# Rescheduling of the RMS-norm statistics, activation-table preloads and the last block transposes in a two-layer encoder kernel

A Trainium2 kernel in Tile, reviewed for correctness before it was run.

## The reference

~~~python
import jax, jax.numpy as jnp
from jax import lax
import numpy as np
D_MODEL = 2048
BATCH = 1
SEQ = 256
DEPTH = 2
N_MIXERS = 2
N_ATTN_LAYERS = (DEPTH + N_MIXERS - 1) // N_MIXERS
N_RNN_LAYERS = DEPTH // N_MIXERS
GRID_W = 64
ROPE_THETA = 10000.0
HEAD_DIM = 128
N_Q_HEADS = D_MODEL // HEAD_DIM
N_KV_HEADS = 4
GQA_GROUP = N_Q_HEADS // N_KV_HEADS
Q_BLOCK = 128
ROPE_AXIS_DIM = HEAD_DIM // 2
ROPE_FREQS = ROPE_AXIS_DIM // 2
QKV_DIM = (N_Q_HEADS + 2 * N_KV_HEADS) * HEAD_DIM
D_RNN = D_MODEL
RNN_BLOCK_W = 256
RNN_BLOCKS = D_RNN // RNN_BLOCK_W
CONV_W = 4
CONV_LEFT = 2
CONV_RIGHT = CONV_W - 1 - CONV_LEFT
LRU_C = 8.0
D_FF = -(-8 * D_MODEL // (3 * 256)) * 256
EPS = 1e-6
kernel_name = "hybrid_axial_gqa_rglru_encoder"
def rms_norm(x, g):
    xf = x.astype(jnp.float32)
    y = xf * lax.rsqrt(jnp.mean(xf * xf, axis=-1, keepdims=True) + EPS)
    return (y * g.astype(jnp.float32)).astype(x.dtype)
def axial_rope_tables(seq_len):
    rows_n = seq_len // GRID_W
    freqs = ROPE_THETA ** (-jnp.arange(ROPE_FREQS, dtype=jnp.float32) / ROPE_FREQS)
    row_ang = jnp.arange(rows_n, dtype=jnp.float32)[:, None, None] * freqs
    col_ang = jnp.arange(GRID_W, dtype=jnp.float32)[None, :, None] * freqs
    shape = (rows_n, GRID_W, ROPE_FREQS)
    ang = jnp.stack([jnp.broadcast_to(row_ang, shape), jnp.broadcast_to(col_ang, shape)], axis=-2)
    ang = ang.reshape(seq_len, 2, ROPE_FREQS)
    return jnp.cos(ang), jnp.sin(ang)
def apply_axial_rope(x, cos, sin):
    xr = x.astype(jnp.float32).reshape(*x.shape[:-1], 2, 2, ROPE_FREQS)
    x1, x2 = xr[..., 0, :], xr[..., 1, :]
    c = cos[None, :, None]
    s = sin[None, :, None]
    out = jnp.stack([x1 * c - x2 * s, x2 * c + x1 * s], axis=-2)
    return out.reshape(x.shape).astype(x.dtype)
def attention_mixer(h, w_qkv, q_gain, k_gain, w_o, cos, sin):
    b, s, _ = h.shape
    qkv = h @ w_qkv
    q, k, v = jnp.split(qkv, [N_Q_HEADS * HEAD_DIM, (N_Q_HEADS + N_KV_HEADS) * HEAD_DIM], axis=-1)
    q = q.reshape(b, s, N_Q_HEADS, HEAD_DIM)
    k = k.reshape(b, s, N_KV_HEADS, HEAD_DIM)
    v = v.reshape(b, s, N_KV_HEADS, HEAD_DIM)
    q = apply_axial_rope(rms_norm(q, q_gain), cos, sin) * (HEAD_DIM ** -0.5)
    k = apply_axial_rope(rms_norm(k, k_gain), cos, sin)
    n_blocks = s // Q_BLOCK
    qb = q.reshape(b, n_blocks, Q_BLOCK, N_KV_HEADS, GQA_GROUP, HEAD_DIM).transpose(1, 0, 2, 3, 4, 5)
    def one_block(q_blk):
        sc = jnp.einsum('bqkgd,bskd->bkgqs', q_blk, k).astype(jnp.float32)
        p = jax.nn.softmax(sc, axis=-1).astype(v.dtype)
        return jnp.einsum('bkgqs,bskd->bqkgd', p, v)
    o = lax.map(one_block, qb)
    o = o.transpose(1, 0, 2, 3, 4, 5).reshape(b, s, N_Q_HEADS * HEAD_DIM)
    return o @ w_o
def depthwise_conv_centred(x, w, bias):
    y = lax.conv_general_dilated(
        x, w[:, None, :], window_strides=(1,), padding=[(CONV_LEFT, CONV_RIGHT)],
        dimension_numbers=('NWC', 'WIO', 'NWC'), feature_group_count=x.shape[-1])
    return y + bias
def block_diag_linear(x, w, bias):
    b, s, _ = x.shape
    xb = x.reshape(b, s, RNN_BLOCKS, RNN_BLOCK_W)
    return jnp.einsum('bsni,nij->bsnj', xb, w).reshape(b, s, D_RNN) + bias
def rg_lru(x, w_a, b_a, w_i, b_i, lam, reverse):
    xf = x.astype(jnp.float32)
    r = jax.nn.sigmoid(block_diag_linear(xf, w_a, b_a).astype(jnp.float32))
    i = jax.nn.sigmoid(block_diag_linear(xf, w_i, b_i).astype(jnp.float32))
    log_a = -LRU_C * r * jax.nn.softplus(-lam.astype(jnp.float32))
    a = jnp.exp(log_a)
    u = jnp.sqrt(-jnp.expm1(2.0 * log_a)) * (i * xf)
    def combine(e1, e2):
        a1, b1 = e1
        a2, b2 = e2
        return a1 * a2, a2 * b1 + b2
    _, hs = lax.associative_scan(combine, (a, u), axis=1, reverse=reverse)
    return hs
def recurrent_mixer(h, w_in, conv_w, conv_b, w_a, b_a, w_i, b_i, lam, w_out):
    xy = h @ w_in
    xb, yb = jnp.split(xy, 2, axis=-1)
    yb = jax.nn.gelu(yb, approximate=True)
    xb = depthwise_conv_centred(xb, conv_w, conv_b)
    h_fwd = rg_lru(xb, w_a[0], b_a[0], w_i[0], b_i[0], lam[0], reverse=False)
    h_bwd = rg_lru(xb, w_a[1], b_a[1], w_i[1], b_i[1], lam[1], reverse=True)
    out = (h_fwd + h_bwd).astype(h.dtype) * yb
    return out @ w_out
def swiglu(h, w_gate, w_up, w_down):
    return (jax.nn.silu(h @ w_gate) * (h @ w_up)) @ w_down
def setup_inputs(seed: int = 0) -> dict:
    key = jax.random.key(seed)
    ks = jax.random.split(key, 24)
    f32 = jnp.float32
    def nrm(k, shape, fan_in):
        return jax.random.normal(k, shape, f32) * (fan_in ** -0.5)
    def small(k, shape, scale=0.01):
        return jax.random.normal(k, shape, f32) * scale
    u = jax.random.uniform(ks[15], (N_RNN_LAYERS, 2, D_RNN), f32, minval=0.9, maxval=0.999)
    s_lam = u ** (1.0 / LRU_C)
    rnn_lambda = jnp.log(s_lam) - jnp.log1p(-s_lam)
    return {
        "x": jax.random.normal(ks[0], (BATCH, SEQ, D_MODEL), f32),
        "norm_mix": 1.0 + small(ks[1], (DEPTH, D_MODEL), 0.02),
        "norm_ffn": 1.0 + small(ks[2], (DEPTH, D_MODEL), 0.02),
        "attn_w_qkv": nrm(ks[3], (N_ATTN_LAYERS, D_MODEL, QKV_DIM), D_MODEL),
        "attn_q_gain": 1.0 + small(ks[4], (N_ATTN_LAYERS, HEAD_DIM), 0.02),
        "attn_k_gain": 1.0 + small(ks[5], (N_ATTN_LAYERS, HEAD_DIM), 0.02),
        "attn_w_o": nrm(ks[6], (N_ATTN_LAYERS, N_Q_HEADS * HEAD_DIM, D_MODEL), N_Q_HEADS * HEAD_DIM),
        "rnn_w_in": nrm(ks[7], (N_RNN_LAYERS, D_MODEL, 2 * D_RNN), D_MODEL),
        "rnn_conv_w": nrm(ks[8], (N_RNN_LAYERS, CONV_W, D_RNN), CONV_W),
        "rnn_conv_b": small(ks[9], (N_RNN_LAYERS, D_RNN)),
        "rnn_w_a": nrm(ks[10], (N_RNN_LAYERS, 2, RNN_BLOCKS, RNN_BLOCK_W, RNN_BLOCK_W), RNN_BLOCK_W),
        "rnn_b_a": small(ks[11], (N_RNN_LAYERS, 2, D_RNN)),
        "rnn_w_i": nrm(ks[12], (N_RNN_LAYERS, 2, RNN_BLOCKS, RNN_BLOCK_W, RNN_BLOCK_W), RNN_BLOCK_W),
        "rnn_b_i": small(ks[13], (N_RNN_LAYERS, 2, D_RNN)),
        "rnn_lambda": rnn_lambda,
        "rnn_w_out": nrm(ks[14], (N_RNN_LAYERS, D_RNN, D_MODEL), D_RNN),
        "ffn_w_gate": nrm(ks[16], (DEPTH, D_MODEL, D_FF), D_MODEL),
        "ffn_w_up": nrm(ks[17], (DEPTH, D_MODEL, D_FF), D_MODEL),
        "ffn_w_down": nrm(ks[18], (DEPTH, D_FF, D_MODEL), D_FF),
    }
def reference(x, norm_mix, norm_ffn, attn_w_qkv, attn_q_gain, attn_k_gain, attn_w_o,
              rnn_w_in, rnn_conv_w, rnn_conv_b, rnn_w_a, rnn_b_a, rnn_w_i, rnn_b_i,
              rnn_lambda, rnn_w_out, ffn_w_gate, ffn_w_up, ffn_w_down):
    seq_len = x.shape[1]
    cos, sin = axial_rope_tables(seq_len)
    for i in range(DEPTH):
        j = i // N_MIXERS
        h = rms_norm(x, norm_mix[i])
        if i % N_MIXERS == 0:
            mix = attention_mixer(h, attn_w_qkv[j], attn_q_gain[j], attn_k_gain[j], attn_w_o[j], cos, sin)
        else:
            mix = recurrent_mixer(h, rnn_w_in[j], rnn_conv_w[j], rnn_conv_b[j], rnn_w_a[j], rnn_b_a[j],
                                  rnn_w_i[j], rnn_b_i[j], rnn_lambda[j], rnn_w_out[j])
        x = x + mix
        x = x + swiglu(rms_norm(x, norm_ffn[i]), ffn_w_gate[i], ffn_w_up[i], ffn_w_down[i])
    return x
_drawn_inputs = setup_inputs
def setup_inputs(seed=0):
    import zlib
    import numpy as np
    out = dict(_drawn_inputs(seed))
    spreads = {}
    factors = {'norm_mix': 3.765,
     'norm_ffn': 2.669,
     'attn_q_gain': 8.0,
     'attn_k_gain': 8.0,
     'rnn_b_a': 44.938,
     'rnn_b_i': 32.626,
     'rnn_conv_b': 3.228}
    for name, (base, spread) in spreads.items():
        noise = np.random.default_rng([zlib.crc32(name.encode()), seed]).standard_normal(out[name].shape)
        drawn = base * np.exp(spread * noise) if base else spread * noise
        out[name] = __import__('jax').numpy.asarray(drawn.astype(out[name].dtype))
    for name, factor in factors.items():
        out[name] = (out[name] * factor).astype(out[name].dtype)
    return out
~~~

## The kernel before

This version passed the check below.

~~~python
from contextlib import ExitStack
from functools import partial
import numpy as np
import concourse.bacc as bacc
import concourse.bass as bass
import concourse.tile as tile
from concourse import mybir
from concourse._compat import with_exitstack
from concourse.bass_utils import run_bass_kernel_spmd
F32 = mybir.dt.float32
F32R = mybir.dt.float32r
AF = mybir.ActivationFunctionType
ALU = mybir.AluOpType
AX = mybir.AxisListType
P = 128
S = 256
D = 2048
KT = D // P
NQ = 16
NKV = 4
GROUP = NQ // NKV
NBLK = 8
DFF = 5632
PARTS = [16, 16, 12]
UNIT = 4
SEVEN = (0, 4)
HALF = 8
CHUNK = HALF * P
WIDE = 512
NW = D // WIDE
COMMON = {"nsq", "ssq", "nm", "nr", "rsq_s"}
EPS = 1e-6
LRU_C = 8.0
GRID_W = 64
WARM = 11
FIRST = 26
ONES = 22
NORM = 9
SPREAD = 22
ROTATE = (6, 10, 14, 18)
KEYS = (52, 55, 58, 61)
VALUE = 30
USUAL = (17, 22, 17, 8, 9)
LATE = ((10, 23, 15, 13, 9), (5, 15, 17, 9, 5))
GATE_BUFS = 4
WHEN = (18, 25, 32, 39, 42, 46, 50, 54, 58, 60, 62, 64, 66, 70, 74)
WHEN_LAST = (5, 9, 13, 17, 19, 20, 21, 24, 24, 25, 26, 27, 33, 39, 39)
PK = {}
_o = 0
for _n, _w in (
    ("norm_mix", 32), ("gains", 2), ("norm_ffn", 32), ("conv_w", 64), ("conv_b", 16),
    ("b_a", 32), ("b_i", 32), ("lam", 32),
):
    PK[_n] = _o
    _o += _w
PKW = _o
PK0 = 34
AXES = [64 * a + 32 * h + f for h in range(2) for a in range(2) for f in range(32)]
@with_exitstack
def trunk(ctx, tc, w, out):
    nc = tc.nc
    act, dve, pool, pe, sync = nc.scalar, nc.vector, nc.gpsimd, nc.tensor, nc.sync
    cst = ctx.enter_context(tc.tile_pool(name="cst", bufs=1))
    wp = ctx.enter_context(tc.tile_pool(name="wp", bufs=3))
    xp = ctx.enter_context(tc.tile_pool(name="xp", bufs=16))
    tp = ctx.enter_context(tc.tile_pool(name="tp", bufs=2))
    scope = [tp]
    ps_a = ctx.enter_context(tc.tile_pool(name="ps_a", bufs=4, space=bass.MemoryType.PSUM))
    ps_m = ctx.enter_context(tc.tile_pool(name="ps_m", bufs=4, space=bass.MemoryType.PSUM))
    uid = [0]
    def nm(s):
        uid[0] += 1
        return f"{s}_{uid[0]}"
    def tmp(tag, shape=(P, S), dt=F32, bufs=2):
        pl = tp if tag in COMMON else scope[-1]
        return pl.tile(list(shape), dt, tag=tag, name=nm(tag), bufs=bufs)
    newest = {}
    def follow(i, j):
        tc.add_manual_dep(
            i.ins, j.ins.name,
            mybir.DependencyInfo(mybir.DependencyClass.NoSync, mybir.DependencyReason.DATA),
            reason="order",
        )
    def load_half(src, pieces=1, then=None):
        raw = wp.tile([P, CHUNK], F32, tag="raw", name=nm("raw"), bufs=5)
        hi = wp.tile([P, CHUNK], F32R, tag="hi", name=nm("hi"), bufs=5)
        lo = wp.tile([P, CHUNK], F32R, tag="lo", name=nm("lo"), bufs=5)
        newest["load"] = sync.dma_start(out=raw.rearrange("p (a b) -> p a b", a=src.shape[1]), in_=src)
        for i in range(pieces):
            sl = slice(i * CHUNK // pieces, (i + 1) * CHUNK // pieces)
            if i == pieces - 1 and then:
                then()
            newest["cast"] = act.copy(hi[:, sl], raw[:, sl])
            dve.tensor_tensor(lo[:, sl], raw[:, sl], hi[:, sl].bitcast(F32), ALU.subtract)
        return hi, lo
    def load_seven(srcs):
        raw, hi, lo = ([wp.tile([P, 2, WIDE], dt, tag=t, name=nm(t), bufs=5) for _ in range(2)]
                       for t, dt in (("raw", F32), ("hi", F32R), ("lo", F32R)))
        for r, src in zip(raw, srcs):
            sync.dma_start(out=r, in_=src)
        sums, hs, ls = (tmp(t, (P, 4, WIDE), dt, bufs=1) for t, dt in (("ws", F32), ("wsh", F32R), ("wsl", F32R)))
        (b11, b21), (b12, b22) = ([r[:, j, :] for j in range(2)] for r in raw)
        t1, t3, t2, t4 = (sums[:, i, :] for i in range(4))
        act.copy(hi[0], raw[0])
        dve.tensor_tensor(lo[0], raw[0], hi[0][:].bitcast(F32), ALU.subtract)
        for o, x, y in ((t1, b11, b12), (t3, b12, b22), (t2, t1, b22), (t4, t2, b21)):
            dve.tensor_tensor(o, x, y, ALU.add)
        act.copy(hi[1][:, 1, :], b22)
        dve.tensor_tensor(lo[1][:, 1, :], b22, hi[1][:, 1, :].bitcast(F32), ALU.subtract)
        for i in range(2):
            sl = slice(2 * i, 2 * i + 2)
            act.copy(hs[:, sl, :], sums[:, sl, :])
            dve.tensor_tensor(ls[:, sl, :], sums[:, sl, :], hs[:, sl, :].bitcast(F32), ALU.subtract)
        got = {f"t{n}": (hs[:, i, :], ls[:, i, :]) for i, n in enumerate((1, 3, 2, 4))}
        for n, i, j in (("b11", 0, 0), ("b21", 0, 1), ("b22", 1, 1)):
            got[n] = hi[i][:, j, :], lo[i][:, j, :]
        return got
    def halves(src):
        return [src[:, a : a + HALF, :] for a in range(0, KT, HALF)]
    def pairs(src):
        return [src[c] for c in range(src.shape[0])]
    def out_order(src, late=1):
        groups = [pairs(src[g]) for g in range(NW)]
        return sum([g[:-late] for g in groups[:2]] + [g[-late:] for g in groups[:2]] + groups[2:], [])
    def ffn_order(l):
        at = np.cumsum([0] + PARTS) // UNIT
        units = []
        for i in range(at[-1]):
            both = [(w[f"w_gate{l}"][i, c], w[f"w_up{l}"][i, c]) for c in range(KT // 2)]
            units.append(sum(([b] if c in SEVEN else list(b) for c, b in enumerate(both)), []))
        seq = sum(units[: at[1]], [])
        for p in range(len(PARTS)):
            more = units[at[p + 1] : at[p + 2]] if p + 1 < len(PARTS) else []
            down = w[f"w_down{l}_{p}"]
            seq += sum(more[:1], []) + (sum(map(pairs, down), []) if more else out_order(down, UNIT // 2)) + sum(more[1:], [])
        return seq
    order = [w["w_k"][i] for i in range(2 * KT // 4)]
    order += sum((halves(w["w_qv"][h % 20]) for h in range(NQ, NQ + 20)), [])
    order += out_order(w["w_o"]) + ffn_order(0)
    for b in range(-1, NBLK):
        xin = range(2 * b + 2, 2 * b + 4) if b + 1 < NBLK else []
        yin = range(KT + 2 * b, KT + 2 * b + 2) if b >= 0 else []
        both = [halves(w["w_in"][c]) for c in (*xin, *yin)]
        order += sum(zip(*both), ()) if b < 0 else sum(both, [])
    order += out_order(w["w_out"]) + ffn_order(1)
    taken = [0]
    def half():
        n = taken[0]
        taken[0] += 1
        if n == 0:
            return load_half(order[n], 2, partial(load_x, 0, 4))
        if n < KT // 2 and n % 2 == 0:
            load_x(2 * n, 4)
        if n == KT // 2 - 2:
            load_tables()
        got = (load_seven if isinstance(order[n], tuple) else load_half)(order[n])
        if n == KT // 2 + 1:
            follow(sync.dma_start(out=x_tm, in_=w["xt"]), newest["load"])
        if n in (KT // 2 + 2, KT // 2 + 3):
            token_squares(n - KT // 2 - 2)
        return got
    def narrow():
        hi, lo = half()
        return [(hi[:, i * P : (i + 1) * P], lo[:, i * P : (i + 1) * P]) for i in range(HALF)]
    clock = [0]
    waiting = []
    def later(delay, fn):
        waiting.append((clock[0] + delay, fn))
    def step():
        clock[0] += 1
        due = [i for i, (t, _) in enumerate(waiting) if t <= clock[0]]
        if due:
            waiting.pop(due[0])[1]()
    def flush():
        while waiting:
            waiting.pop(0)[1]()
    def new_acc():
        return ps_a.tile([P, 2 * S], F32, tag="acc", name=nm("acc"))
    TURNED = ((0, 0), (0, 1), (1, 1), (1, 0))
    def blocks(acc, wt, xs, k0, total=KT):
        for i in range(0, len(wt), 2):
            last = k0 + i + 2 == total
            for n, (j, part) in enumerate(TURNED):
                k, w, stop = k0 + i + j, wt[i + j][part], last and n == 3
                if part:
                    pe.matmul(acc[:, S:], w, xs[k][:, :S], start=False, stop=stop)
                else:
                    pe.matmul(acc, w, xs[k], start=(k == 0), stop=stop)
                if n % 2:
                    step()
    def project(xs):
        acc = new_acc()
        for k0 in range(0, len(xs), HALF):
            blocks(acc, narrow(), xs, k0, len(xs))
        return acc
    def three(o, hi, lo, x, start, stop):
        pe.matmul(o, hi, x[:, :S], start=start, stop=False)
        pe.matmul(o, hi, x[:, S:], start=False, stop=False)
        pe.matmul(o, lo, x[:, :S], start=False, stop=stop)
    def project_sums(xs, n):
        banks = [new_acc() for _ in range(n)]
        for k0 in range(0, KT, HALF):
            wts = [narrow() for _ in banks]
            for i in range(0, HALF, HALF // n):
                for bank, wt in zip(banks, wts):
                    for k in range(k0 + i, k0 + i + HALF // n):
                        three(bank[:, :S], *wt[k - k0], xs[k], k == 0, k == KT - 1)
                        step()
        return [(bank[:, :S], bank[:, S:]) for bank in banks]
    def block(xs, k, a):
        return tuple(xs[k][:, s + a * P : s + (a + 1) * P] for s in (0, S))
    def product(o, x, wt, start, stop):
        (xh, xl), (wh, wl) = x, wt
        pe.matmul(o, xh, wh, start=start, stop=False)
        pe.matmul(o, xl, wh, start=False, stop=False)
        step()
        pe.matmul(o, xh, wl, start=False, stop=stop)
        step()
    def wide(accs, xs, k0, total, fresh=None):
        hi, lo = half()
        fresh = fresh or (k0 == 0, k0 == 0)
        for j in range(CHUNK // WIDE):
            k = k0 + j
            wh, wl = (t[:, j * WIDE : (j + 1) * WIDE] for t in (hi, lo))
            for a in range(2):
                product(accs[a], block(xs, k, a), (wh, wl), j == 0 and fresh[a], k == total - 1)
    def wide_project(xs, total):
        accs = [new_acc() for _ in range(2)]
        for k0 in range(0, total, 2):
            wide(accs, xs, k0, total)
        return accs
    def add_residual(g, accs, norm, store=False):
        for a in range(2):
            o = x_tm[:, a, g * WIDE : (g + 1) * WIDE]
            dve.tensor_tensor(o, o, accs[a], ALU.add)
            if store:
                sync.dma_start(out=out[:, a, g * WIDE : (g + 1) * WIDE], in_=o)
        if norm is not None:
            norm.add(g)
    def groups(xs, total, ready, between, done):
        front = [[new_acc() for _ in range(2)] for _ in range(2)]
        for accs in front:
            for k0 in range(0, ready, 2):
                wide(accs, xs, k0, total)
        between()
        for g in range(NW):
            for k0 in range(ready, total, 2) if g < 2 else ():
                wide(front[g], xs, k0, total)
            done(g, front[g] if g < 2 else wide_project(xs, total))
    def output(xs, norm, close):
        def between():
            flush()
            close()
        groups(xs, KT, KT - 2, between, partial(add_residual, norm=norm))
        norm.finish()
    def evac(acc, tag):
        t = tmp(tag, bufs=4)
        act.copy(t, acc[:, S:])
        dve.tensor_tensor(t, acc[:, :S], t, ALU.add)
        return t
    def split(dst, src):
        dve.tensor_copy(dst[:, :S], src)
        dve.tensor_tensor(dst[:, S:], src, dst[:, :S].bitcast(F32), ALU.subtract)
    x_tm = cst.tile([P, 2, D], F32, tag="x", name="x")
    ident = cst.tile([P, P], F32, tag="ident", name="ident")
    pk = cst.tile([P, PKW], F32, tag="pk", name="pk")
    at = ctx.enter_context(ExitStack())
    ap = at.enter_context(tc.tile_pool(name="ap", bufs=2))
    scope.append(ap)
    xq = [ap.tile([P, 4, S], F32, tag=f"xq{k}", name=f"xq{k}", bufs=1) for k in range(KT // 4)]
    cn = ap.tile([P, 2 * S], F32, tag="cn", name="cn", bufs=1)
    ones = cst.tile([P, P], F32, tag="ones", name="ones")
    act.dma_start(out=pk[:, :PK0], in_=w["pk"][:, :PK0])
    pool.memset(ones, 1.0)
    idle = ps_m.tile([P, P], F32, tag="pm", name=nm("pm"))
    for i in range(WARM):
        pe.matmul(idle, ones, ones, start=True, stop=True)
    rope_c, rope_s = cn[:, :S], cn[:, S:]
    def col(name, i):
        o = PK[name] + i
        return pk[:, o : o + 1]
    def turn_blocks(src, engines, own=None):
        turned = tmp("turned", (P, 2, WIDE), bufs=1)
        own = tmp("hid", (P, 2, WIDE), bufs=1) if own is None else own
        dve.transpose(turned, src)
        t = own.rearrange("p a (b c) -> p (a b) c", c=S)
        for i in range(4):
            of = turned[32 * i : 32 * i + 32].rearrange("p a (k j c) -> p k a j c", k=4, j=4)
            for j in range(4):
                to = t[32 * j : 32 * j + 32].rearrange("p k (a i c) -> p k a i c", a=2, i=4)
                eng = engines[(4 * i + j) % len(engines)]
                (eng.copy if eng is act else eng.tensor_copy)(to[:, :, :, i, :], of[:, :, :, j, :])
        return t
    class Norm:
        def __init__(self, gname, gofs):
            self.g = (gname, gofs)
            self.xs = []
            self.ss = tmp("ssq", (P, 2, NW))
            self.forms = {}
        def scale(self, src):
            k = len(self.xs)
            g = col(self.g[0], self.g[1] + k)
            t = xp.tile([P, 2 * S], F32R, tag="xg", name=nm("xg"), bufs=16)
            act.activation(t[:, :S], src, AF.Copy, scale=g)
            dve.scalar_tensor_tensor(t[:, S:], src, g, t[:, :S].bitcast(F32), ALU.mult, ALU.subtract)
            self.xs.append(t)
        def square(self, g, a):
            sq = tmp("nsq", (P, WIDE), bufs=1)
            o = x_tm[:, a, g * WIDE : (g + 1) * WIDE]
            return act.activation(sq, o, AF.Square, accum_out=self.ss[:, a, g : g + 1])
        def add(self, g):
            self.turn(g)
            for a in range(2):
                self.square(g, a)
        def turn(self, g):
            t = turn_blocks(x_tm[:, :, g * WIDE : (g + 1) * WIDE], (act, pool))
            for k in range(4):
                self.scale(t[:, k, :])
            for i in range(2):
                if self.g[0] == "norm_ffn" and 2 * g + i in SEVEN:
                    self.form(2 * g + i, t[:, 2 * i : 2 * i + 2, :])
        def form(self, c, src):
            v, t = tmp("fv", (P, 2, S), bufs=1), tmp("fw", (P, 4, P), bufs=1)
            for j in range(2):
                act.activation(v[:, j, :], src[:, j, :], AF.Copy, scale=col(self.g[0], self.g[1] + 2 * c + j))
            (a11, a21), (a12, a22) = ([v[:, j, a * P : (a + 1) * P] for a in range(2)] for j in range(2))
            for i, x, y, op in (
                (0, a21, a22, ALU.subtract), (1, a11, a21, ALU.subtract),
                (2, t[:, 0, :], a11, ALU.subtract), (3, a12, t[:, 2, :], ALU.add),
            ):
                pool.tensor_tensor(t[:, i, :], x, y, op)
            hi, lo = (tmp(f"f{n}", (P, 4, P), F32R, bufs=len(SEVEN)) for n in "hl")
            act.copy(hi, t)
            dve.tensor_tensor(lo, t, hi[:].bitcast(F32), ALU.subtract)
            self.forms[c] = [(hi[:, i, :], lo[:, i, :]) for i in range(4)]
        def mean(self):
            ms = tmp("nm", (P, 2))
            dve.tensor_reduce(ms, self.ss, AX.X, ALU.add)
            return ms
        def finish(self):
            ms = self.mean()
            dve.tensor_scalar(ms, ms, 1.0 / D, EPS, ALU.mult, ALU.add)
            self.r = rsqrt(ms, "nr")
        def spread(self):
            dg, pst = tmp("dg", bufs=1), ps_m.tile([P, 2 * S], F32, tag="pm", name=nm("pm"))
            for a in range(2):
                sl = slice(a * P, a * P + P)
                dve.tensor_scalar(dg[:, sl], ident, self.r[:, a : a + 1], None, ALU.mult)
                pe.matmul(pst[:, sl], ones, dg[:, sl], start=True, stop=True)
            self.row = tmp("row", bufs=1)
            act.copy(self.row, pst[:, :S])
    def rsqrt(v, tag):
        shape = v.shape
        r = tmp(tag, shape)
        t = tmp("rsq_t" if shape[1] == S else "rsq_s", shape)
        table_act(t, v, AF.Ln)
        table_act(r, t, AF.Exp, scale=-0.5)
        dve.tensor_tensor(t, v, r, ALU.mult)
        dve.scalar_tensor_tensor(t, t, -0.5, r, ALU.mult, ALU.mult)
        dve.scalar_tensor_tensor(r, t, 1.5, r, ALU.add, ALU.mult)
        return r
    prev = [None]
    def table_op(i):
        if prev[0] is not None:
            follow(i, prev[0])
        prev[0] = i
    def table_act(*a, **k):
        table_op(act.activation(*a, **k))
    def ln_exp_tables():
        table_op(act.preload_act_table_set("natural_log_exp_and_others"))
    ln_exp_tables()
    n0 = Norm("norm_mix", 0)
    def load_x(k0, n):
        a = k0 % 4
        sync.dma_start(out=xq[k0 // 4][:, a : a + n, :], in_=w["x"][:, k0 : k0 + n, :])
        for k in range(n):
            n0.scale(xq[k0 // 4][:, a + k, :])
    eb = ap.tile([P, S], F32, tag="eb", name="eb", bufs=1)
    ebt = ap.tile([P, 2], F32, tag="ebt", name="ebt", bufs=1)
    gq = ap.tile([P, 1], F32, tag="gq", name="gq", bufs=1)
    rope = []
    r_t = []
    def token_squares(g):
        for i in range(NW):
            follow(n0.square(2 * g + i // 2, i % 2), newest["cast"])
    def load_tables():
        sync.dma_start(out=cn, in_=w["cn"][:, : 2 * S])
        sync.dma_start(out=ident, in_=w["cn"][:, 2 * S :])
        dve.tensor_scalar(gq, col("gains", 0), float(P) ** -0.5, None, ALU.mult)
        tabs = [ap.tile([P, S], F32, tag=f"rope{k}", name=f"rope{k}", bufs=1) for k in range(2)]
        for t, src in zip(tabs, (rope_c, rope_s)):
            act.activation(t, src, AF.Copy, scale=gq)
        for src in (rope_c, rope_s):
            act.activation(src, src, AF.Copy, scale=col("gains", 1))
        rope.extend([tabs, (rope_c, rope_s)])
    def first_rms():
        ms = n0.mean()
        dve.tensor_scalar(ebt, ms, EPS / D, EPS * EPS, ALU.mult, ALU.add)
        dg = eb
        for a in range(2):
            dve.tensor_scalar(dg[:, a * P : (a + 1) * P], ident, ebt[:, a : a + 1], None, ALU.mult)
        dve.tensor_scalar(ms, ms, 1.0 / D, EPS, ALU.mult, ALU.add)
        r_t.append(rsqrt(ms, "rt0"))
        keys_values()
        def over_tokens():
            pst = ps_m.tile([P, 2 * S], F32, tag="pm", name=nm("pm"))
            for a in range(2):
                sl = slice(a * P, a * P + P)
                pe.matmul(pst[:, sl], ones, dg[:, sl], start=True, stop=True)
            act.copy(eb, pst[:, :S])
        later(ONES, over_tokens)
    k_acc = [new_acc() for _ in range(NKV)]
    for i in range(2 * KT // 4):
        wt = narrow()
        for j in range(2):
            blocks(k_acc[2 * (i % 2) + j], wt[4 * j : 4 * j + 4], n0.xs, 4 * (i // 2))
    later(FIRST, first_rms)
    def rope_sum(y, tabs, dst, eng=pool):
        c, s = tabs
        b = tmp("hb")
        for i in range(2):
            j = 1 - i
            eng.tensor_tensor(b[64 * j : 64 * j + 64], y[64 * i : 64 * i + 64], s[64 * i : 64 * i + 64], ALU.mult)
        eng.tensor_tensor(dst, y, c, ALU.mult)
        eng.tensor_tensor(dst, dst, b, ALU.add)
    def key(h, acc):
        y = evac(acc, "hy")
        sq = tmp("hsq" if h < 2 else "hq")
        pair = tmp("pr", (P, 2, S)) if h % 2 == 0 else None
        kf.extend([pair[:, i, :] for i in range(2)] if pair is not None else [])
        def rotate():
            act.activation(sq, y, AF.Square)
            rope_sum(y, rope[1], kf[h], dve)
        def stage():
            pst = ps_m.tile([P, 2 * S], F32, tag="pm", name=nm("pm"))
            pe.matmul(pst[:, :S], ones, sq, start=True, stop=True)
            v = tmp("fg")
            dve.scalar_tensor_tensor(v, pst[:, :S], 1.0 / P, eb, ALU.mult, ALU.add)
            dve.tensor_tensor(kf[h], kf[h], rsqrt(v, "fu"), ALU.mult)
            split(kT[h], kf[h])
        later(ROTATE[h], rotate)
        later(KEYS[h], stage)
    kf = []
    kT, vt = [], []
    def keys_values():
        kv = [ap.tile([P, 2, 2 * S], F32R, tag=f"xq{k}", name=f"kv{k}", bufs=1) for k in range(KT // 4)]
        kT.extend(kv[h // 2][:, h % 2, :] for h in range(NKV))
        vt.extend(kv[2 + h // 2][:, h % 2, :].rearrange("p (a b d) -> p a b d", a=2, b=2) for h in range(NKV))
    for h in range(NKV):
        key(h, k_acc[h])
    def value(h, acc):
        t = evac(acc, "hy")
        def stage():
            pst = ps_m.tile([P, 2 * S], F32, tag="pm", name=nm("pm"))
            for a in range(2):
                pe.transpose(pst[:, a * P : (a + 1) * P], t[:, a * P : (a + 1) * P], ident)
            for a in range(2):
                src, r = pst[:, a * P : (a + 1) * P], r_t[0][:, a : a + 1]
                act.activation(vt[h][:, 0, a, :], src, AF.Copy, scale=r)
                dve.scalar_tensor_tensor(vt[h][:, 1, a, :], src, r, vt[h][:, 0, a, :].bitcast(F32), ALU.mult, ALU.subtract)
        later(VALUE, stage)
    for h in range(NKV):
        value(h, project(n0.xs))
    sync.dma_start(out=pk[:, PK0:], in_=w["pk"][:, PK0:])
    def attend(h, acc, dst):
        late = h >= NQ - 1
        eng = dve if late else pool
        d_sum, d_sc, d_turn, d_val, d_split = LATE[h - NQ] if h >= NQ - 2 else USUAL
        g = h // GROUP
        y = evac(acc, "hy")
        q = tmp("hq")
        rope_sum(y, rope[0], q, eng)
        qs = tmp("qs", (P, 2 * S), F32R)
        ms = tmp("ms", (P, 2))
        def sums():
            yt = ps_m.tile([P, 2, P], F32, tag="pm", name=nm("pm"))
            for a in range(2):
                pe.transpose(yt[:, a, :], y[:, a * P : (a + 1) * P], ident)
            for a in range(2):
                act.activation(yt[:, a, :], yt[:, a, :], AF.Square, accum_out=ms[:, a : a + 1])
        def scores():
            sc = ps_m.tile([P, 2, S], F32, tag="pm", name=nm("pm"))
            for a in range(2):
                three(sc[:, a, :], qs[:, a * P : (a + 1) * P], qs[:, S + a * P : S + (a + 1) * P], kT[g], True, True)
            v = tmp("hv2", (P, 2))
            dve.scalar_tensor_tensor(v, ms, 1.0 / P, ebt, ALU.mult, ALU.add)
            f = rsqrt(v, "hf2")
            mx = tmp("mx", (P, 2))
            dve.tensor_reduce(mx, sc, AX.X, ALU.max, negate=True)
            dve.tensor_tensor(mx, mx, f, ALU.mult)
            pr = tmp("pr", (P, 2, S))
            sm = tmp("sm", (P, 2))
            for a in range(2):
                o = slice(a, a + 1)
                table_act(pr[:, a, :], sc[:, a, :], AF.Exp, bias=mx[:, o], scale=f[:, o], accum_out=sm[:, o])
            rs = tmp("rs", (P, 2))
            dve.reciprocal(rs, sm)
            for a in range(2):
                eng.tensor_scalar(pr[:, a, :], pr[:, a, :], rs[:, a : a + 1], 1.0, ALU.mult, ALU.mult)
            def turn():
                pt = ps_m.tile([P, 2, S], F32, tag="pm", name=nm("pm"))
                for b in range(2):
                    for a in range(2):
                        pe.transpose(pt[:, b, a * P : (a + 1) * P], pr[:, a, b * P : (b + 1) * P], ident)
                pT = tmp("pT", (P, 2, 2 * S), F32R)
                act.copy(pT[:, :, :S], pt)
                dve.tensor_tensor(pT[:, :, S:], pt, pT[:, :, :S].bitcast(F32), ALU.subtract)
                def values():
                    po = ps_m.tile([P, 2 * S], F32, tag="pm", name=nm("pm"))
                    for b in range(2):
                        three(po[:, :S], vt[g][:, 0, b, :], vt[g][:, 1, b, :], pT[:, b, :], b == 0, b == 1)
                    split(dst, po[:, :S])
                later(d_val, values)
            later(d_turn, turn)
        later(d_split, partial(split, qs, q))
        later(d_sum, sums)
        later(d_sc, scores)
    def act_four():
        return xp.tile([P, UNIT, 2 * S], F32R, tag="act", name=nm("act"), bufs=5)
    def act_tiles(n):
        return [t[:, i, :] for t in [act_four() for _ in range(n // UNIT)] for i in range(UNIT)]
    o_t = act_tiles(NQ)
    for h in range(NQ):
        attend(h, project(n0.xs), o_t[h])
    cs = cst.tile([P, 32], F32, tag="cs", name="cs")
    ncs = cst.tile([P, 32], F32, tag="ncs", name="ncs")
    def decay_constants():
        lam = pk[:, PK["lam"] : PK["lam"] + 32]
        e, s, s2, q = (tmp(f"lr{i}", (P, 32), bufs=1) for i in range(4))
        dve.tensor_scalar(s, lam, -1.0, None, ALU.mult)
        dve.tensor_tensor(e, lam, s, ALU.max)
        table_act(e, e, AF.Exp, scale=-1.0)
        dve.tensor_scalar(s2, e, 2.0, None, ALU.add)
        dve.reciprocal(s2, s2)
        dve.tensor_tensor(e, e, s2, ALU.mult)
        dve.tensor_tensor(s2, e, e, ALU.mult)
        dve.tensor_scalar(q, s2, 2.0 / 15.0, 2.0 / 13.0, ALU.mult, ALU.add)
        for d in (11, 9, 7, 5, 3, 1):
            dve.tensor_tensor(q, q, s2, ALU.mult)
            dve.tensor_scalar(q, q, 2.0 / d, None, ALU.add)
        dve.tensor_tensor(q, q, e, ALU.mult)
        dve.scalar_tensor_tensor(q, s, 0.0, q, ALU.max, ALU.add)
        dve.tensor_scalar(cs, q, LRU_C, None, ALU.mult)
        dve.tensor_scalar(ncs, q, -LRU_C, None, ALU.mult)
    ft = []
    def begin_ffn():
        scope.pop()
        ft.append(ExitStack())
        scope.append(ft[0].enter_context(tc.tile_pool(name="fp", bufs=2)))
    def end_attention():
        decay_constants()
        at.close()
        begin_ffn()
    nf = Norm("norm_ffn", 0)
    output(o_t, nf, end_attention)
    def ffn(norm, nxt):
        def bank():
            return ps_m.tile([P, 2 * S], F32, tag="pm", name=nm("pm"))
        def unit():
            xs, r = norm.xs, [norm.r[:, a : a + 1] for a in range(2)]
            m1, p5, p7, p6 = (bank() for _ in range(4))
            c11, c21, c12, c22 = (new_acc() for _ in range(4))
            for c in range(KT // 2):
                if c not in SEVEN:
                    wide((c11, c21), xs, 2 * c, KT, (False, False))
                    wide((c12, c22), xs, 2 * c, KT, (False, c == 1))
                    continue
                wt, first, end = half(), c == SEVEN[0], c == SEVEN[-1]
                n1, n3, n2, n4 = norm.forms[c]
                a11, a12, a22 = block(xs, 2 * c, 0), block(xs, 2 * c + 1, 0), block(xs, 2 * c + 1, 1)
                for o, x, y in ((m1, a11, "b11"), (p5, n1, "t1"), (p7, n3, "t3"), (p6, n2, "t2")):
                    product(o, x, wt[y], first, end)
                for o, x, y in ((c21, a22, "t4"), (c11, a12, "b21"), (c12, n4, "b22")):
                    product(o, x, wt[y], first, False)
                if end:
                    base, v, u, x = (tmp(f"e{i}", (P, 2 * S), bufs=1) for i in range(4))
                    act.copy(base, m1)
                    dve.tensor_tensor(u, base, p6, ALU.add)
                    dve.tensor_tensor(v, u, p5, ALU.subtract)
                    dve.tensor_tensor(u, u, p7, ALU.add)
                    dve.tensor_tensor(x, u, p5, ALU.subtract)
            h = tmp("hid", (P, 2, 2 * S), bufs=1)
            for o, y, b in ((base, base, c11), (u, u, c21)):
                dve.tensor_tensor(o, y, b, ALU.add)
            for a, (o, y, b) in enumerate(((base, v, c12), (u, x, c22))):
                table_act(o, o, AF.Silu, scale=r[a])
                dve.tensor_tensor(h[:, a, :], b, y, ALU.subtract)
                dve.scalar_tensor_tensor(h[:, a, :], h[:, a, :], r[a], o, ALU.mult, ALU.mult)
            t, ht = act_four(), turn_blocks(h, (act,), h)
            act.copy(t[:, :, :S], ht)
            dve.tensor_tensor(t[:, :, S:], ht, t[:, :, :S].bitcast(F32), ALU.subtract)
            return [t[:, k, :] for k in range(UNIT)]
        hid = sum((unit() for _ in range(PARTS[0] // UNIT)), [])
        for p in range(len(PARTS)):
            last = p == len(PARTS) - 1
            cur = hid
            hid = [] if last else unit()
            if last:
                groups(cur, PARTS[p], PARTS[p] - UNIT, lambda: None, partial(add_residual, norm=nxt, store=nxt is None))
            else:
                for g in range(NW):
                    add_residual(g, wide_project(cur, PARTS[p]), None)
                hid += sum((unit() for _ in range(PARTS[p + 1] // UNIT - 1)), [])
        if nxt is not None:
            nxt.finish()
        scope.pop()
        ft.pop().close()
    nr = Norm("norm_mix", KT)
    ffn(nf, nr)
    rt = ctx.enter_context(ExitStack())
    scope.append(rt.enter_context(tc.tile_pool(name="rp", bufs=2)))
    later(SPREAD, nr.spread)
    def conv_branch(ct, bank):
        acc, run = bank
        b = tmp("cb", (P, S + 4))
        pool.memset(b[:, 0:2], 0.0)
        pool.memset(b[:, S + 2 : S + 4], 0.0)
        dve.tensor_tensor(b[:, 2 : S + 2], acc, nr.row, ALU.mult)
        xc = tmp("xc", bufs=4)
        act.activation(run, b[:, 0:S], AF.Identity, bias=col("conv_b", ct), scale=col("conv_w", ct))
        for k in range(1, 4):
            o = xc if k == 3 else run
            dve.scalar_tensor_tensor(o, b[:, k : k + S], col("conv_w", KT * k + ct), run, ALU.mult, ALU.add)
        xs = tmp("xs", (P, 2 * S), F32R, bufs=4)
        split(xs, xc)
        return xc, xs
    def gelu_branch(ct):
        acc, y = project_sums(nr.xs, 1)[0]
        if ct >= KT - 2:
            y = tmp("gl")
        dve.tensor_tensor(y, acc, nr.row, ALU.mult)
        return y
    gate_w = {}
    def load_gates(n):
        if n >= 4 * NBLK:
            return
        b, g = divmod(n, 4)
        lo = tmp("glo", (P, 4, P), F32R, bufs=GATE_BUFS)
        hi = tmp("ghi", (P, 4, P), F32R, bufs=GATE_BUFS)
        raw = tmp("graw", (P, 4, P), bufs=2)
        sync.dma_start(out=raw, in_=w["w_gates"][b, :, 4 * g : 4 * g + 4, :])
        act.copy(hi, raw)
        pool.tensor_tensor(lo, raw, hi[:].bitcast(F32), ALU.subtract)
        gate_w[n] = hi, lo
    class Block:
        def __init__(self, b):
            self.b = b
            self.eng = pool if b < NBLK - 1 else dve
            self.xcs, self.ys = [], []
            self.gate, self.th, self.hs = {}, {}, {}
        def gelu(self):
            for y in self.ys:
                table_act(y, y, AF.Gelu_apprx_tanh)
        def gates(self, g):
            b = self.b
            hi, lo = gate_w.pop(4 * b + g)
            pst = ps_m.tile([P, 2 * S], F32, tag="pm", name=nm("pm"))
            for j in range(2):
                o = pst[:, j * S : (j + 1) * S]
                for k in range(2):
                    m = 2 * k + j
                    x = self.xcs[k][1]
                    three(o, hi[:, m, :], lo[:, m, :], x, k == 0, k == 1)
            load_gates(4 * b + g + GATE_BUFS)
            for j in range(2):
                bias = col("b_a" if g < 2 else "b_i", (g % 2) * KT + 2 * b + j)
                sg = tmp(f"sg{g}")
                table_act(sg, pst[:, j * S : (j + 1) * S], AF.Sigmoid, bias=bias)
                if g >= 2:
                    pool.tensor_tensor(sg, sg, self.xcs[j][0], ALU.mult)
                else:
                    self.th[g, j] = pst[:, j * S : (j + 1) * S]
                    c = g * KT + 2 * b + j
                    table_act(self.th[g, j], sg, AF.Tanh, scale=cs[:, c : c + 1])
                self.gate[g, j] = sg
        def decay(self, d, j):
            a, th, c = self.gate[d, j], self.th[d, j], d * KT + 2 * self.b + j
            table_act(a, a, AF.Exp, scale=ncs[:, c : c + 1])
            q = tmp("sq", bufs=4)
            act.activation(q, a, AF.Square)
            dve.scalar_tensor_tensor(th, q, 1.0, th, ALU.add, ALU.mult)
        def scan(self, d, j):
            a, th = self.gate[d, j], self.th[d, j]
            table_act(th, th, AF.Sqrt)
            dve.tensor_tensor(th, th, self.gate[2 + d, j], ALU.mult)
            h = tmp("h", bufs=4)
            if d == 0:
                dve.tensor_tensor_scan(h, a, th, 0.0, ALU.mult, ALU.add)
            else:
                dve.tensor_tensor_scan(h[:, ::-1], a[:, ::-1], th[:, ::-1], 0.0, ALU.mult, ALU.add)
                self.eng.tensor_tensor(self.hs[j], self.hs[j], h, ALU.add)
            self.hs.setdefault(j, h)
        def finish(self, j):
            y = self.ys[j]
            dve.tensor_tensor(y, self.hs[j], y, ALU.mult)
            split(g_t[2 * self.b + j], y)
    g_t = act_tiles(KT)
    units = [(d, j) for j in range(2) for d in range(2)]
    blk = nxt = None
    for b in range(-1, NBLK):
        blk, nxt = nxt, Block(b + 1) if b + 1 < NBLK else None
        if blk:
            work = [partial(blk.gates, g) for g in range(4)]
            work += [partial(blk.decay, *u) for u in units]
            work += [partial(blk.scan, *u) for u in units]
            work += [blk.gelu] + [partial(blk.finish, j) for j in range(2)]
            when = WHEN if nxt else WHEN_LAST
            for t, fn in zip(when, work):
                later(t, fn)
        if nxt:
            banks = [] if blk else project_sums(nr.xs, 2)
            nxt.xcs = [
                conv_branch(2 * b + 2 + i, banks[i] if banks else project_sums(nr.xs, 1)[0]) for i in range(2)
            ]
            if not blk:
                for g in range(GATE_BUFS):
                    load_gates(g)
        if blk:
            blk.ys = [gelu_branch(2 * b + i) for i in range(2)]
    def end_recurrence():
        rt.close()
        begin_ffn()
    nf = Norm("norm_ffn", KT)
    output(g_t, nf, end_recurrence)
    ffn(nf, None)
def _tiles(a):
    k, n = a.shape
    return np.ascontiguousarray(a.reshape(k // P, P, n // P, P).transpose(2, 1, 0, 3))
def _wide(a):
    k, n = a.shape
    return np.ascontiguousarray(a.reshape(k // (2 * P), 2, P, n // WIDE, WIDE).transpose(3, 0, 2, 1, 4))
def _feat(a):
    return a.reshape(-1, P).T
def _consts():
    f = np.float32
    nf = P // 4
    freqs = f(10000.0) ** (-np.arange(nf, dtype=f) / f(nf))
    p = np.array(AXES)
    t = np.arange(S)
    axis, half, fr = p // 64, (p % 64) // 32, freqs[p % 32]
    pos = np.where(axis[:, None] == 0, (t // GRID_W)[None, :], (t % GRID_W)[None, :]).astype(f)
    ang = pos * fr[:, None]
    sgn = np.where(half == 0, f(1.0), f(-1.0))[:, None]
    eye = np.eye(P, dtype=f)
    return np.ascontiguousarray(np.concatenate([np.cos(ang), np.sin(ang) * sgn, eye], 1).astype(f))
def kernel(**inp):
    inp = {k: np.asarray(v) for k, v in inp.items()}
    pk = np.concatenate(
        [
            _feat(inp["norm_mix"]), np.stack([inp["attn_q_gain"][0], inp["attn_k_gain"][0]], 1)[AXES],
            _feat(inp["norm_ffn"]), _feat(inp["rnn_conv_w"][0]),
            _feat(inp["rnn_conv_b"][0]), _feat(inp["rnn_b_a"][0]), _feat(inp["rnn_b_i"][0]),
            _feat(inp["rnn_lambda"][0]),
        ],
        1,
    )
    w_qkv = inp["attn_w_qkv"][0]
    heads = np.arange((NQ + NKV) * P).reshape(-1, P)[:, AXES].reshape(-1)
    w_qk, w_v = w_qkv[:, heads], w_qkv[:, (NQ + NKV) * P :]
    w_k = w_qk[:, NQ * P :].reshape(4, 4, P, 2, 2, P).transpose(0, 3, 2, 4, 1, 5)
    w_k = np.ascontiguousarray(w_k).reshape(8, P, HALF, P)
    arr = {
        "x": np.ascontiguousarray(inp["x"][0].reshape(S, KT, P).transpose(2, 1, 0)),
        "xt": np.ascontiguousarray(inp["x"][0].reshape(2, P, D).transpose(1, 0, 2)),
        "pk": np.ascontiguousarray(pk),
        "cn": _consts(),
        "w_qv": _tiles(np.concatenate([w_qk[:, : NQ * P], w_v], 1)),
        "w_k": w_k,
        "w_o": _wide(inp["attn_w_o"][0]),
        "w_in": _tiles(inp["rnn_w_in"][0]),
        "w_out": _wide(inp["rnn_w_out"][0]),
    }
    gates = np.concatenate([inp["rnn_w_a"][0], inp["rnn_w_i"][0]], 0)
    gates = gates.reshape(4, NBLK, 2, P, 2, P).transpose(1, 3, 0, 2, 4, 5)
    arr["w_gates"] = np.ascontiguousarray(gates).reshape(NBLK, P, 16, P)
    for l in range(2):
        for m in ("gate", "up"):
            arr[f"w_{m}{l}"] = _wide(inp[f"ffn_w_{m}"][l])
        r0 = 0
        for p, n in enumerate(PARTS):
            arr[f"w_down{l}_{p}"] = _wide(inp["ffn_w_down"][l][r0 * P : (r0 + n) * P])
            r0 += n
    nc = bacc.Bacc("TRN2", target_bir_lowering=False, num_devices=1)
    w = {n: nc.dram_tensor(f"in_{n}_dram", a.shape, F32, kind="ExternalInput").ap() for n, a in arr.items()}
    out = nc.dram_tensor("out_0_dram", (P, 2, D), F32, kind="ExternalOutput").ap()
    with tile.TileContext(nc, schedule_with_timeline_sim=True) as tc:
        with tc.manual_schedule(engines={mybir.EngineType.PE}):
            trunk(tc, w, out)
    r = run_bass_kernel_spmd(nc, [{f"in_{n}_dram": a for n, a in arr.items()}], core_ids=[0])
    got = np.asarray(r.results[0]["out_0_dram"])
    return np.ascontiguousarray(got.transpose(1, 0, 2)).reshape(1, S, D)
~~~

## The change

The change retimes the small norm operations so that they disturb the matmul stream less. The first norm's sums of squares are spread over four weight loads, two per load, and the delays `FIRST`, `ONES`, `KEYS` and `SPREAD` move to match. For the later norms, the final reduction and rsqrt run inside `Norm.add` as soon as the last group's squares exist, ahead of the last block transpose, whose copies now also use VectorE. The ln/exp table set is loaded ahead of time, so the rsqrt does not wait for a table switch.

~~~diff
--- before.py
+++ after.py
@@ -32,14 +32,14 @@
 EPS = 1e-6
 LRU_C = 8.0
 GRID_W = 64
 WARM = 11
-FIRST = 26
-ONES = 22
+FIRST = 41
+ONES = 2
 NORM = 9
-SPREAD = 22
+SPREAD = 26
 ROTATE = (6, 10, 14, 18)
-KEYS = (52, 55, 58, 61)
+KEYS = (46, 49, 52, 55)
 VALUE = 30
 USUAL = (17, 22, 17, 8, 9)
 LATE = ((10, 23, 15, 13, 9), (5, 15, 17, 9, 5))
 GATE_BUFS = 4
@@ -155,9 +155,9 @@
             load_tables()
         got = (load_seven if isinstance(order[n], tuple) else load_half)(order[n])
         if n == KT // 2 + 1:
             follow(sync.dma_start(out=x_tm, in_=w["xt"]), newest["load"])
-        if n in (KT // 2 + 2, KT // 2 + 3):
+        if KT // 2 + 2 <= n < KT // 2 + 2 + NW:
             token_squares(n - KT // 2 - 2)
         return got
     def narrow():
         hi, lo = half()
@@ -251,9 +251,8 @@
         def between():
             flush()
             close()
         groups(xs, KT, KT - 2, between, partial(add_residual, norm=norm))
-        norm.finish()
     def evac(acc, tag):
         t = tmp(tag, bufs=4)
         act.copy(t, acc[:, S:])
         dve.tensor_tensor(t, acc[:, :S], t, ALU.add)
@@ -308,13 +307,15 @@
             sq = tmp("nsq", (P, WIDE), bufs=1)
             o = x_tm[:, a, g * WIDE : (g + 1) * WIDE]
             return act.activation(sq, o, AF.Square, accum_out=self.ss[:, a, g : g + 1])
         def add(self, g):
-            self.turn(g)
             for a in range(2):
                 self.square(g, a)
-        def turn(self, g):
-            t = turn_blocks(x_tm[:, :, g * WIDE : (g + 1) * WIDE], (act, pool))
+            if g == NW - 1:
+                self.finish()
+            self.turn(g, (act, pool) if g < NW - 1 else (dve, act, dve, pool))
+        def turn(self, g, engines):
+            t = turn_blocks(x_tm[:, :, g * WIDE : (g + 1) * WIDE], engines)
             for k in range(4):
                 self.scale(t[:, k, :])
             for i in range(2):
                 if self.g[0] == "norm_ffn" and 2 * g + i in SEVEN:
@@ -380,10 +381,10 @@
     gq = ap.tile([P, 1], F32, tag="gq", name="gq", bufs=1)
     rope = []
     r_t = []
     def token_squares(g):
-        for i in range(NW):
-            follow(n0.square(2 * g + i // 2, i % 2), newest["cast"])
+        for a in range(2):
+            follow(n0.square(g, a), newest["cast"])
     def load_tables():
         sync.dma_start(out=cn, in_=w["cn"][:, : 2 * S])
         sync.dma_start(out=ident, in_=w["cn"][:, 2 * S :])
         dve.tensor_scalar(gq, col("gains", 0), float(P) ** -0.5, None, ALU.mult)
@@ -595,15 +596,15 @@
             last = p == len(PARTS) - 1
             cur = hid
             hid = [] if last else unit()
             if last:
+                if nxt is not None:
+                    ln_exp_tables()
                 groups(cur, PARTS[p], PARTS[p] - UNIT, lambda: None, partial(add_residual, norm=nxt, store=nxt is None))
             else:
                 for g in range(NW):
                     add_residual(g, wide_project(cur, PARTS[p]), None)
                 hid += sum((unit() for _ in range(PARTS[p + 1] // UNIT - 1)), [])
-        if nxt is not None:
-            nxt.finish()
         scope.pop()
         ft.pop().close()
     nr = Norm("norm_mix", KT)
     ffn(nf, nr)
@@ -717,8 +718,9 @@
                     load_gates(g)
         if blk:
             blk.ys = [gelu_branch(2 * b + i) for i in range(2)]
     def end_recurrence():
+        ln_exp_tables()
         rt.close()
         begin_ffn()
     nf = Norm("norm_ffn", KT)
     output(g_t, nf, end_recurrence)
~~~

## The check

The check is the build for the chip, then a run in the instruction-level simulator with its race detector on. The run must end, and the outputs must be finite and agree with the reference within bounds. The ways it can end:

A. it passes
B. a data race: two accesses to the same memory (SBUF, PSUM or DRAM) that nothing orders, a PSUM bank conflict among them
C. a semaphore race: a wait that different increments can meet, or an increment or clear that is not ordered with a wait and can change what the wait sees
D. deadlock or hang: instructions wait on each other for ever, whether the build finds the cycle, the simulator stops, or the run times out
E. NaN or inf turns up in an output or on the way
F. wrong values: finite, but they differ from the reference by more than the check allows
G. a read of memory that was never written or still holds another tile's data, or an access out of bounds
H. the build refuses the kernel: no space, an operand or instruction that the hardware rules do not allow, or a check of the builder such as low-precision accumulation
I. the chip stops the program with an error

## The review, before the run

**First norm: are all eight `ss` columns written before they are read?** This is the tightest place.
- `token_squares(g)` now writes `ss[:, 0:2, g]` at loads n = 10 to 13. With `NW` = 4, `KT // 2 + 2 <= n < KT // 2 + 2 + NW` covers g = 0..3.
- `blocks` steps twice per pair, so a `narrow()` of eight tiles gives 8 steps and a `project` gives 16.
- The key phase takes loads 0 to 7. `later(FIRST, first_rms)` follows, so counting from there, load 8 is at step 0, load 10 at 16, load 12 at 32 and load 13 at 40.
- `first_rms` is due at 41. It sits at index 0 of `waiting` and runs on the first step after load 13, whose `half()` has already issued `token_squares(3)`. At 40 or less, the reduce would have read unwritten columns. 41 is the smallest value that works, and it does work.

**Consumers of `first_rms`.**
- `over_tokens` is due at 43 and is the only item due then.
- Key 0 is due at 46. Value 0 is also due at 46 (16 + 30). Key 0 was queued first, so value 0 runs at 47. Keys 1 to 3 follow at 49, 52 and 55.
- All of them come after `keys_values()` fills `kT` and `vt`, after `r_t` is appended, and after `act.copy(eb, ...)`. The `ROTATE` entries, at most 18, have filled `kf`.
- The first `attend` starts at step 80 and its `scores` at 102. The "hq", "pr" and "hy" slots it reuses were last read by the key and value stages.

**Deadlock with PE in fixed order.**
- At step 43 PE waits for `dg`, hence for the squares, hence for the `x_tm` DMA and the cast of load 13. That cast needs the `hi` slot of load 8 (`bufs=5`), whose matmuls are earlier in PE order. There is no cycle.
- The "pm" tiles from 43 to 55 rotate over four banks. Each is drained by ACT or DVE work that needs only earlier PE work.
- The kv tiles reuse the `xq` slots, whose only readers, in `scale`, are all issued by load 6.

**Later norms.**
- `Norm.add` squares group 3, then calls `finish()`, then `turn`. `groups` calls `done` for g = 0..3 in order, so all eight columns precede the reduce.
- Both removed `finish()` calls are covered, since `output` and the last FFN part reach `add(3)` through `add_residual`. The final FFN passes `norm=None` and needs no finish.
- `norm.r` is set before `unit()` and before `nr.spread`.
- "nm", "nr" and "rsq_s" stay in the long-lived `tp` pool.

**`SPREAD` = 26.** `project_sums(nr.xs, 2)` makes 32 steps. `spread` runs at step 26, and `conv_branch` reads `nr.row` after step 32.

**VectorE in `turn_blocks`.**
- With four engines the index is j, giving DVE, ACT, DVE, POOL. `eng is act` still selects `copy`.
- Each access has 32 partitions starting at a multiple of 32, with three free dimensions in fp32. GpSimd already runs the same patterns through `tensor_copy`.
- DVE already shifts partitions in `rope_sum` for the keys.
- The writes to `own` are disjoint, and `turned` and `own` are tracked tiles. The fp32 copy leaves the values unchanged.

**Table loads.**
- `ln_exp_tables()` goes through `table_op`, so it is ordered after the last Silu or Gelu and before the next Ln.
- In between only Copy and Square run. The Trainium skill's page on activation LUTs says cheap functions are in every set, and both already run under this set at the start.
- A preload in mid-stream, carrying a manual dependency of its own, is new. It touches no tile.

**Space and numerics.** No tile or tag is added or enlarged. The arithmetic is the same, and only its order of issue moves.

**Least trusted:** `FIRST = 41` against load 13 at step 40, with no spare step. The mid-stream preload comes next.

Chances: A 92%, B 1%, C 1%, D 2%, E 1%, F 1%, G 1%, H 1%, I 0%.

Forecast: A.

## The result

The version passed the check.

## An earlier try

An earlier version of this change read memory that it had not written, or went out of bounds:

~~~text
RuntimeError: Attempt to read data for sbuf tensor ssq_2_102 (id: 15) accessed memory that's partially uninitialized
~~~

From that version to this one:

~~~diff
--- before.py
+++ after.py
@@ -33,12 +33,12 @@
 LRU_C = 8.0
 GRID_W = 64
 WARM = 11
-FIRST = 26
-ONES = 12
+FIRST = 41
+ONES = 2
 NORM = 9
 SPREAD = 26
 ROTATE = (6, 10, 14, 18)
-KEYS = (42, 45, 48, 51)
+KEYS = (46, 49, 52, 55)
 VALUE = 30
 USUAL = (17, 22, 17, 8, 9)
 LATE = ((10, 23, 15, 13, 9), (5, 15, 17, 9, 5))
~~~

## Which parts matter

Each of these was run through the same check:

- the change without its part at lines 36 to 41 (from `FIRST = 26`) of the kernel before: read memory that it had not written, or went out of bounds ("RuntimeError: Attempt to read data for sbuf tensor ssq_2_102 (id: 15) accessed memory that's partially uninitialized")
- the change without its part at lines 159 to 159 (from `if n in (KT // 2 + 2, KT // 2 + 3):`) of the kernel before: read memory that it had not written, or went out of bounds ("RuntimeError: Attempt to read data for sbuf tensor ssq_2_102 (id: 15) accessed memory that's partially uninitialized")

## Why

**First norm's sums of squares.** `ss` of `n0` has eight columns. Each call of the new `token_squares(g)` writes two of them, for a = 0 and 1 of one g. `KT // 2 + 2 <= n < KT // 2 + 2 + NW` calls it at loads 10, 11, 12 and 13.

The key loop takes loads 0 to 7. Each later `narrow()` of eight tiles makes 8 steps. Counted from `later(FIRST, first_rms)`, load 8 is taken at step 0, load 10 at 16, load 11 at 24, load 12 at 32 and load 13 at 40.

`first_rms` is due at 41 and was queued before the key items. It therefore runs on the first step after load 13 is taken. By then every square is in code order ahead of `dve.tensor_reduce(ms, self.ss, AX.X, ALU.add)`, and Tile orders the read after those writes.

A read that comes earlier in code order gets no such edge to a later write. The runs show this:
- The earlier try had `FIRST = 26`. At step 26 only loads 10 and 11 had issued squares, so g = 2 and 3 were unwritten. The tool reported that `ssq_2_102` was "partially uninitialized".
- Leaving out the constants puts `FIRST` back at 26 and gives the same message.
- Leaving out the new load range keeps two calls, for g = 0 and 1, although each call now writes only one group. Columns for g = 2 and 3 are then never written, whatever `FIRST` is. The message is the same.

The name fits. `nm` numbers the idle "pm" tile 1 and the `ssq` of `n0` 2. In the kernel before, each call wrote two groups, so step 26 was late enough. By the count, 41 is the smallest working value; `FIRST = 40` was not run.

**The constants move together.** `first_rms` writes the diagonal into `eb` through `dg = eb`. `over_tokens`, due at 41 + 2 = 43, replaces it with the row that the keys read. `KEYS` starts at 46, after that. With `FIRST = 41` and the old `ONES = 22`, the row would arrive at 63. Key stages at 46 to 55 would read a written but wrong `eb`, which a check for unwritten memory would not flag (not run).

**Moved `finish()`.** `add(3)` squares both halves and then calls `self.finish()`, and `groups` calls `done` for g = 0 to 3 in order. All eight columns are therefore written first. `norm.r` exists before `unit()` or `spread` reads it. "nm", "nr", "ssq" and "rsq_s" are in `COMMON`, so they live in `tp` and outlast the FFN pool. A call one group earlier would have read unwritten columns (not run).

**`SPREAD = 26`.** `project_sums(nr.xs, 2)` makes 32 steps, and `conv_branch` reads `nr.row` after it. A delay above 32 would leave `nr.row` missing when the kernel is traced (not run).

**VectorE copies and table preloads.** The copies write disjoint parts of `own` from `turned`; Tile tracks both tiles. The preloads go through `table_op`, which places them after the last Silu or Gelu and before the next Ln. Only Copy and Square run on ScalarE in between.

**Not settled.** No run shown isolates the moved `finish()`, `SPREAD`, the engine list or the preloads, so their safety rests on reading and on the pass of the whole. No timing is shown, so any gain in speed is open.

## On a chip

The pass does not show how the two mid-stream preloads and the other table loads combine on a chip. The Trainium skill's page on activation LUTs states that a function missing from the active set raises no fault and gives a wrong, smooth-looking result, so a clean status would not settle it; a comparison of outputs on a chip could. No chip run is shown.

## The review in hindsight

The forecast was right. The deciding step was the count of loads against steps: "load 10 at 16, load 12 at 32 and load 13 at 40", set against `first_rms` due at 41. The statement that an earlier value would read unwritten columns agrees with the earlier try and with the run without the new constants, which both failed at 26. The run without the new load range confirms the other half of the same check, that four calls are needed to fill eight columns.

Naming `FIRST = 41` as the least trusted place pointed at the read on which every failing run broke, though the run without the new load range broke for too few calls and not for `FIRST`. The review checked that `eb` is refilled at 43 before key 0 reads it at 46. It did not say that a key stage between 41 and 43 would not show as an unwritten read, because `eb` already holds the diagonal, nor that `eb` is of the order of `EPS`, so the output values might hardly move. That omission does not affect the verdict.

## What to carry to other kernels

When work that fills a buffer is spread over more trips, recount when the last piece is issued and compare it with the step at which the reader is issued. Here the writers moved from two loads to four, and the runs that kept the reader at step 26 failed on a partially unwritten tile. Check also that the number of calls times the columns per call still covers the whole buffer, since the run with the old load range failed on that.
